# A change to a kernel

A Trainium2 kernel in raw Bass. Each change is traced through the code before it is run; then its result is given, and at the end why.

## The inputs

From the reference program:

~~~python
D_MODEL = 2048
BATCH = 1
SEQ = 512
DEPTH = 1
DEC_BATCH = 1
DEC_SEQ = 64
PAST_LEN = 128
CHUNK = 64
N_META = 16
HEAD_DIM = 64
MIX_WIDTH = D_MODEL
FOX_WIDTH = MIX_WIDTH // 2
SWA_WIDTH = MIX_WIDTH - FOX_WIDTH
N_FOX_HEADS = FOX_WIDTH // HEAD_DIM
N_SWA_HEADS = SWA_WIDTH // HEAD_DIM
N_SWA_KV = N_SWA_HEADS // 4
SWA_GROUP = N_SWA_HEADS // N_SWA_KV
SWA_KV_WIDTH = N_SWA_KV * HEAD_DIM
WINDOW = 128
WINDOW_CHUNKS = WINDOW // CHUNK
N_BUCKETS = 32
MAX_DISTANCE = 128
Q_BLOCK = 128
ALPHA = (2 * DEPTH) ** 0.25
BETA = (8 * DEPTH) ** -0.25
LN_EPS = 1e-5
NEG = -1e30
SCALE = HEAD_DIM ** -0.5
SPLIT_SIZES = (FOX_WIDTH, FOX_WIDTH, FOX_WIDTH, FOX_WIDTH, N_FOX_HEADS,
               SWA_WIDTH, SWA_KV_WIDTH, SWA_KV_WIDTH, SWA_WIDTH)
IN_COLS = sum(SPLIT_SIZES)
kernel_name = "hybrid_fox_swa_streaming_step"
_drawn_inputs = setup_inputs
def setup_inputs(seed: int = 0) -> dict:
    key = jax.random.key(seed)
    ks = jax.random.split(key, 16)
    swa_len = min(WINDOW, PAST_LEN)
    f32 = jnp.float32
    return {
        "x_prompt": jax.random.normal(ks[0], (BATCH, SEQ, D_MODEL), f32),
        "x_sample": jax.random.normal(ks[1], (DEC_BATCH, DEC_SEQ, D_MODEL), f32),
        "cache_fox_k": jax.random.normal(ks[2], (DEPTH, DEC_BATCH, PAST_LEN, N_FOX_HEADS, HEAD_DIM), f32),
        "cache_fox_v": jax.random.normal(ks[3], (DEPTH, DEC_BATCH, PAST_LEN, N_FOX_HEADS, HEAD_DIM), f32),
        "cache_fox_logf": jax.nn.log_sigmoid(2.0 + jax.random.normal(ks[4], (DEPTH, DEC_BATCH, PAST_LEN, N_FOX_HEADS), f32)),
        "cache_swa_k": jax.random.normal(ks[5], (DEPTH, DEC_BATCH, swa_len, N_SWA_KV, HEAD_DIM), f32),
        "cache_swa_v": jax.random.normal(ks[6], (DEPTH, DEC_BATCH, swa_len, N_SWA_KV, HEAD_DIM), f32),
        "meta_tokens": jax.random.normal(ks[7], (N_META, D_MODEL), f32),
        "w_in": jax.random.normal(ks[8], (DEPTH, D_MODEL, IN_COLS), f32) * D_MODEL ** -0.5,
        "b_forget": 2.0 + 0.5 * jax.random.normal(ks[9], (DEPTH, N_FOX_HEADS), f32),
        "swa_sinks": 0.5 * jax.random.normal(ks[10], (DEPTH, N_SWA_HEADS), f32),
        "rel_bias": 0.1 * jax.random.normal(ks[11], (N_BUCKETS, N_SWA_HEADS), f32),
        "w_out": jax.random.normal(ks[12], (DEPTH, MIX_WIDTH, D_MODEL), f32) * (MIX_WIDTH ** -0.5 * BETA),
        "ln_g": 1.0 + 0.05 * jax.random.normal(ks[13], (DEPTH, D_MODEL), f32),
        "ln_b": 0.02 * jax.random.normal(ks[14], (DEPTH, D_MODEL), f32),
    }
def setup_inputs(seed=0):
    import zlib
    import numpy as np
    out = dict(_drawn_inputs(seed))
    spreads = {}
    factors = {'cache_fox_k': 4.382,
     'cache_fox_v': 3.027,
     'cache_fox_logf': 8.0,
     'swa_sinks': 52.661,
     'rel_bias': 24.237,
     'ln_b': 2.793}
    for name, (base, spread) in spreads.items():
        noise = np.random.default_rng([zlib.crc32(name.encode()), seed]).standard_normal(out[name].shape)
        drawn = base * np.exp(spread * noise) if base else spread * noise
        out[name] = __import__('jax').numpy.asarray(drawn.astype(out[name].dtype))
    for name, factor in factors.items():
        out[name] = (out[name] * factor).astype(out[name].dtype)
    return out
~~~

## The kernel

This version passes the check below. Parts that the changes do not touch are left out, as marked.

~~~python
from contextlib import ExitStack
import numpy as np
import concourse.bass as bass
from concourse import mybir
F32 = mybir.dt.float32
F32R = mybir.dt.float32r
ALU = mybir.AluOpType
ACT = mybir.ActivationFunctionType
AX = mybir.AxisListType.X
P = 128
D_MODEL = 2048
SEQ, DEC_SEQ, PAST, N_META = 512, 64, 128, 16
HD, CHUNK = 64, 64
N_HEADS = 16
# ... lines 15 to 20 left out
KO = D_MODEL // P
WARM = 5
TOK = N_META + SEQ + DEC_SEQ
NQ = SEQ + DEC_SEQ
NEW = N_META + SEQ
C_LEN = NEW + PAST + DEC_SEQ
C_SAMPLE = NEW
KEYS = NEW + DEC_SEQ + PAST
FOX_PAIRS = SWA_PAIRS = N_HEADS // 2
# ... lines 30 to 35 left out
W_LEN = KO * P
X_CUTS = [0, 1, 2, 4, 6, 8, 10, 12, 14, 16]
X_PARTS = len(X_CUTS) - 1
MT = 5
NORM_CUTS = 4
REL = 384
# ... lines 42 to 55 stand in the diff
V_NEW, V_CACHE = 5, 6
def t5_bucket(rel):
    half, exact = N_BUCKETS // 2, N_BUCKETS // 4
# ... lines 59 to 136 left out
class Stretch:
# ... lines 138 to 140 left out
        self.kind, self.g, self.kvs = kind, g, kvs
        self.turn_before, self.keep, self.first = turn_before, keep, first
# ... lines 143 to 162 left out
    def duo(self, k):
        return self.d0 + k
    def after(self, k, u):
        return UNITS * (self.duo(k) - 1) + u + 1
# ... lines 167 to 192 left out
def build(nc, xT, w_all, w_ff, b_f, lf_cache, k_cache, v_cache, sinks, rel, keep_k, keep_v,
          x_p, x_s, ln_g, ln_b, y_p, y_s, fkT, fvT, lf_out, skT, svT, kept_k, kept_v):
    ctx = ExitStack()
    with ctx:
        place = [(nc.sbuf_base + 63) // 64 * 64]
        def sb(name, shape, dt, at=None):
            size = int(np.prod(shape[1:])) * 4
            if at is None:
                at = place[0]
                place[0] += (size + 31) // 32 * 32
            return nc.alloc_sbuf_tensor_at(name, shape, dt, offset=at)
        def sem(name):
            return ctx.enter_context(nc.semaphore(name))
        xh_at = place[0]
        x_at = place[0]
# ... lines 208 to 217 stand in the diff
        w_raw_at = place[0]
        w_raw = [sb(f"w_raw{i}", [P, W_LEN], F32) for i in range(2)]
        wh = [sb(f"wh{i}", [P, W_LEN], F32R) for i in range(2)]
# ... lines 221 to 223 left out
        x_raw = sb("x_raw", [P, KO, TOK], F32, at=place[0])
        tb_at = place[0]
        tb = sb("tb", [P, SLOTS, 2, N_META + SEQ], F32)
# ... lines 227 to 229 left out
        keys_at = place[0]
        assert keys_at == tb_at + KO // 2 * TOK * 4
# ... lines 232 to 234 left out
        first_part, diff_part, mid_part, last_part = (
            sb(n, [P, HALF], F32) for n in ("first_part", "diff_part", "mid_part", "last_part"))
        place[0] = max(place[0], tb_at + KO * TOK * 4)
        kT_at = place[0]
        kT = sb("kT", [P, TOK], F32)
        vT = sb("vT", [P, TOK], F32)
        pts = [sb("pt0", [P, 2, 4, P], F32), sb("pt1", [P, 2, 3, P], F32)]
        cbc_at = place[0]
        cbc = sb("cbc", [P, 2, C_LEN], F32)
# ... lines 244 to 249 left out
        cq = sb("cq", [P, 5, N_HEADS], F32)
        sink = sb("sink", [P, N_HEADS], F32)
# ... lines 252 to 256 left out
                                           for i in range(4))
        sink_pair, neg_sink, own_meta = (small[:, 24 + 2 * i:26 + 2 * i] for i in range(3))
# ... lines 259 to 269 stand in the diff
        early, late = slice(0, HALF), slice(HALF, TOK)
        A, B = slice(0, CUT_LEN), slice(CUT_LEN, 2 * CUT_LEN)
        FRONT, BACK = slice(0, 2 * CUT_LEN), slice(2 * CUT_LEN, W_LEN)
        for i, at in ((2, tb_at), (3, kT_at + 128)):
            wh.append(sb(f"wh{i}", [P, W_LEN], F32R, at=at))
            wl.append(sb(f"wl{i}", [P, W_LEN], F32R, at=at + 4 * W_LEN))
        rows_at = [x_at + KO * 2 * NQ * 4 + 4 * D_MODEL * i for i in range(3)] + [keys_at, keys_at + 4 * D_MODEL]
        rows = [sb(f"rows{m}", [P, D_MODEL], F32, at=at) for m, at in enumerate(rows_at)]
# ... lines 278 to 285 left out
        gain = sb("gain", [P, D_MODEL], F32, at=w_raw_at)
        shift = sb("shift", [P, D_MODEL], F32, at=w_raw_at + 4 * W_LEN)
# ... lines 288 to 293 stand in the diff
        mix_rows = nc.dram_tensor("mix_rows", [PAIRS, P, NQ], F32, kind="Internal").ap()
        x_loaded = [sem(f"x_loaded{i}") for i in range(X_PARTS)]
# ... lines 296 to 298 left out
        front_loaded = [sem("front_loaded0"), sem("front_loaded1")]
        back_loaded = [sem("back_loaded0"), sem("back_loaded1")]
# ... lines 301 to 306 stand in the diff
        back_high, back_low = [sem("back_high0"), sem("back_high1")], [sem("back_low0"), sem("back_low1")]
        right_high, right_low = sem("right_high"), sem("right_low")
# ... lines 309 to 313 left out
        unit_done = sem("unit_done")
# ... lines 315 to 320 left out
        gates_summed, gate_step, gate_exp = sem("gates_summed"), sem("gate_step"), sem("gate_exp")
        c_ready, c_stored, cq_turned, cq_ready = (sem(n) for n in ("c_ready", "c_stored", "cq_turned", "cq_ready"))
# ... lines 323 to 332 left out
        mix_loaded = [sem(f"mix_loaded{i}") for i in range(len(MIX_PARTS))]
# ... lines 334 to 408 left out
        def _(sp):
            for what, i in opening:
                if what == "x":
                    sp.dma_start(x_raw[:, x_part(i), :], xT[:, x_part(i), :]).then_inc(x_loaded[i], 16)
                elif i != 1:
                    slot, a = w_part(i)
                    sp.dma_start(w_raw[slot][:, a], w_all[slot, :, a]).then_inc(w_part_loaded[i], 16)
                if what == "x" and i == 1:
                    sp.dma_start(wff, w_ff).then_inc(wff_loaded, 16)
                if what == "x" and i == X_PARTS - 1:
                    for dst, src in ((gate_half(bf, 0), b_f), (gate_half(bf, 1), b_f), (lfc, lf_cache), (relT, rel),
                                     (sink[:], sinks.partition_broadcast(P))):
                        sp.dma_start(dst, src).then_inc(small_loaded, 16)
            def load_part(d, f, part, loaded):
                tile = 2 * d + f
                sp.dma_start(w_raw[f][:, part], w_all[bass.ds(tile, 1), :, part].rearrange("a p n -> p (a n)")
# ... lines 425 to 449 stand in the diff
                sp.dma_start(to, mix_rows[a:b].rearrange("a p n -> p a n")).then_inc(mix_loaded[i], 16)
            load_next_front(DUOS - 1, 1)
            load_next_front(DUOS - 1, 0)
            sp.wait_ge(unit_done, UNITS * (DUOS - 2) + 3)
            sp.wait_ge(mix_stored, 16 * (PAIRS - 3))
# ... lines 455 to 462 stand in the diff
            sp.wait_ge(v_stored, 16 * KV_SETS)
            load_mixed(4)
            def load_weights(t, slot):
                sp.wait_ge(w_high, 2 * t + 2)
                sp.wait_ge(w_low, 2 * t + 2)
                sp.dma_start(w_raw[slot][:], w_all[bass.ds(t + PROJ_TILES, 1)].rearrange("a p n -> p (a n)")
                             ).then_inc(w_loaded[slot], 16)
            with sp.Fori(1, OUT_TILES // 2) as j:
                load_weights(2 * j, 0)
                load_weights(2 * j + 1, 1)
            for i, (dst, src) in enumerate(((gain, ln_g), (shift, ln_b))):
                sp.wait_ge(w_high, 2 * (OUT_TILES + 1 + i))
                sp.wait_ge(w_low, 2 * (OUT_TILES + 1 + i))
                sp.dma_start(dst[:], src.partition_broadcast(P)).then_inc(norm_loaded, 16)
            for i, m in enumerate(last_order):
                for j in range(NORM_CUTS):
                    c = norm_cut(j)
                    sp.wait_ge(normed, NORM_CUTS * i + j + 1)
                    out = y_p[m * P:(m + 1) * P, c] if m < 4 else y_s[:, c]
                    sp.dma_start(out, rows[m][row_range(m), c]).then_inc(y_stored, 16)
            sp.wait_ge(y_stored, NORM_CUTS * 16 * MT)
        @block.gpsimd
        def _(pool):
# ... lines 486 to 510 left out
            def first_loads(st):
                pool.wait_ge(gates_summed, 1)
                pool.wait_ge(x_low, X_PARTS)
                nc.gpsimd.memset(gate_terms[0:GATE_ROWS, 0:2, :], 0.0).then_inc(z_cleared, 1)
# ... lines 515 to 530 stand in the diff
                nc.gpsimd.memset(k_low[0:HD, 1, :].bitcast(F32), 0.0).then_inc(zeros, 1)
                pool.dma_start(lf_out, lfT).then_inc(lf_stored, 16)
                pool.wait_ge(c_stored, 16)
                for head in range(2):
                    pool.dma_start(cbc[:, head, :], c_rows[head:head + 1, :].rearrange("a n -> (a n)")
# ... lines 536 to 548 left out
            def load_bias(g):
                for i, (a, b, lo, hi) in enumerate(((0, CHUNK, 0, 3 * CHUNK), (CHUNK, P, CHUNK, 2 * P))):
# ... lines 551 to 559 left out
            def run(st):
# ... lines 561 to 568 left out
                if kv is not None:
                    pool.wait_ge(corner_summed, st.duo(0))
                    pool.wait_ge(top_summed, st.duo(0))
# ... lines 572 to 621 left out
        def _(act):
            def weights_high(t, slot, half, free=None, split=False):
                raw = slot % 2
                if split:
                    act.wait_ge((front_loaded, back_loaded)[half][raw], 16 * DUOS)
                elif half == 0:
                    act.wait_ge(w_loaded[raw], 8 * (t - raw))
# ... lines 629 to 631 left out
                nc.scalar.activation(wh[slot][:, a], w_raw[raw][:, a], ACT.Copy).then_inc(w_high, 1)
            def front_parts(d, free):
                act.wait_ge(front_loaded[0], 16 * d)
                act.wait_ge(*free)
                nc.scalar.activation(wh[0][:, FRONT], w_raw[0][:, FRONT], ACT.Copy).then_inc(front_high, 1)
            def back_parts(d, f, free):
                act.wait_ge(back_loaded[f], 16 * d)
                act.wait_ge(*free)
                nc.scalar.activation(wh[f][:, BACK], w_raw[f][:, BACK], ACT.Copy).then_inc(back_high[f], 1)
            def seven_part(d, free):
                act.wait_ge(seven_made, d)
                act.wait_ge(*free)
                nc.scalar.activation(wh[1][:, B], w_sum[:, A], ACT.Copy).then_inc(seven_high, 1)
            def six_part(d, free):
                act.wait_ge(six_made, d)
                act.wait_ge(*free)
                nc.scalar.activation(wh[1][:, A], w_raw[0][:, A], ACT.Copy).then_inc(six_high, 1)
            def five_part(d, free):
                act.wait_ge(five_made, d)
                act.wait_ge(*free)
                nc.scalar.activation(wh[0][:, A], w_raw[1][:, A], ACT.Copy).then_inc(five_high, 1)
            def right_part(d, free):
                act.wait_ge(front_loaded[1], 16 * d)
                act.wait_ge(*free)
                nc.scalar.activation(wh[1][:, A], w_raw[1][:, B], ACT.Copy).then_inc(right_high, 1)
            def four_part(d):
                act.wait_ge(four_made, d)
                nc.scalar.activation(wh[1][:, B], w_sum[:, B], ACT.Copy).then_inc(four_high, 1)
            def keep_first(st, k):
                act.wait_ge(unit_done, st.after(k, 0))
                if st.first:
                    act.wait_ge(silu_done, 2)
                else:
                    act.wait_ge(bottom_summed, st.duo(k) - 1)
                nc.scalar.activation(first_part[:], ps[:, TOP, 0:HALF], ACT.Copy).then_inc(first_kept, 1)
            def evacuate(st, k, f, h):
# ... lines 668 to 672 left out
                act.wait_ge(summed, st.duo(k))
# ... lines 674 to 686 left out
                else:
                    for other, done in enumerate((k_high, k_doubled)):
                        for head in range(2):
                            nc.scalar.activation(k2[head_rows(head ^ other), head, first:first + width],
                                                 kT[head_rows(head), first:first + width], ACT.Copy).then_inc(done, 1)
            def keep_meta(src):
                return nc.scalar.activation(v_twice[:].rearrange("p (o n) -> p o n", o=2),
                                            src.rearrange("p (o n) -> p o n", o=1).broadcast_to([P, 2, N_META]), ACT.Copy)
            def cached_high(st):
                act.wait_ge(k_cached, 16 * st.kv + 16)
                for head in range(2):
                    for to in (head_rows(0), head_rows(1)):
                        ins = nc.scalar.activation(k2[to, head, TOK:], kc[head_rows(head), :], ACT.Copy)
                ins.then_inc(kc_high, 1)
            def probabilities(st, i):
                tile, n = st.kind.TILES[i], 5 * st.g + i + 1
                act.wait_ge(max_ready, n)
                for head in range(2):
                    t, nm = tb[:, i % SLOTS, head, 0:st.kind.keys(tile)], neg_max[:, i % 3, head:head + 1]
# ... lines 706 to 710 left out
            def scale_rows(st, i):
                act.wait_ge(recip_done, 5 * st.g + i + 1)
                first = N_META if st.kind.meta(st.kind.TILES[i]) else 0
                for head in range(2):
                    row = tb[:, i % SLOTS, head, first:st.kind.keys(st.kind.TILES[i])]
                    nc.scalar.activation(row, row, ACT.Copy, scale=recip[:, i % 3, head:head + 1]).then_inc(scaled, 1)
            def keep_turned(st, i):
# ... lines 718 to 723 left out
                ins = nc.scalar.activation(pts[i % 2][:, :, 0:n, :], st.turned_of_both(ps, n), ACT.Copy)
                if st.kind.meta(tile):
                    ins = nc.scalar.activation(pt_meta[0:2 * N_META, i % 2, :], st.turn_meta_out(ps, n), ACT.Copy)
                ins.then_inc(turned_read, 1)
            def opening_splits(st):
                slot, a = w_part(1)
                act.dma_start(w_raw[slot][:, a], w_all[slot, :, a]).then_inc(w_part_loaded[1], 16)
                for what, i in opening:
                    if what == "x":
                        act.wait_ge(x_loaded[i], 16)
                        nc.scalar.activation(xh[:, x_part(i), :], x_raw[:, x_part(i), :], ACT.Copy
                                             ).then_inc(x_high, 1)
                    else:
                        slot, a = w_part(i)
# ... lines 738 to 749 stand in the diff
                    ins = nc.scalar.activation(gate_half(e, h), ps[HD * h + 32:HD * h + 32 + N_HEADS, O_BANK + h, 0:HALF],
                                               ACT.Copy)
                ins.then_inc(gates_joined, 1)
                seven_part(1, (passed, 2))
                six_part(1, (passed, 2))
                for h, done in enumerate((v_read, v_first)):
# ... lines 756 to 758 left out
                    nc.scalar.activation(vT[:, h * HALF:(h + 1) * HALF], ps[:, h, 0:HALF], ACT.Copy).then_inc(done, 1)
                back_parts(1, 0, (projected[1], 1))
                act.wait_ge(sum_made, 4)
                nc.scalar.activation(xh[:, first_x, late], x_raw[:, first_x, late], ACT.Copy).then_inc(sum_high, 1)
                act.wait_ge(gate_step, 2)
                nc.scalar.activation(e, az, ACT.Exp, scale=-1.0).then_inc(gate_exp, 1)
                for h in range(2):
                    act.wait_ge(projected[h], 2)
# ... lines 767 to 774 stand in the diff
                    act.wait_ge(mix_loaded[part], 16)
                else:
                    act.wait_ge(gated, 2 * ko + 2)
                nc.scalar.activation(mix_parts[:, ko, 0:NQ], mix_source(ko), ACT.Copy).then_inc(mix_high, 1)
            def run(st):
                if st.first:
                    opening_splits(st)
                for s in range(st.end + 1):
                    k, u = divmod(s, UNITS)
# ... lines 784 to 790 left out
                    if inside:
                        d, last = st.duo(k), st.last and k == len(st.duos) - 1
                        if u == 1:
                            keep_first(st, k)
# ... lines 795 to 800 stand in the diff
                            four_part(d)
                        if u == 6:
                            evacuate(st, k, 0, 0)
                        if u == 7 and not last:
                            front_parts(d + 1, (unit_done, st.after(k, 6)))
                        if u == 10:
                            evacuate(st, k, 1, 0)
                        if u == 11 and not last:
                            seven_part(d + 1, (unit_done, st.after(k, 10)))
                            six_part(d + 1, (unit_done, st.after(k, 7)))
                        if u == 13:
                            evacuate(st, k, 0, 1)
                            if not last:
                                back_parts(d + 1, 0, (unit_done, st.after(k, 12)))
                        if u == 7 and last:
                            weights_high(0, 0, 0, (unit_done, st.after(k, 6)), True)
                        if u == 13 and last:
                            weights_high(0, 0, 1, (unit_done, st.after(k, 12)), True)
                        if last and u in (11, 12):
                            act.wait_ge(unit_done, st.after(k, 10))
# ... lines 821 to 830 left out
            def join_sample(summed, bank):
                act.wait_ge(out_summed, summed)
                nc.scalar.activation(sample_high[P - DEC_SEQ:, :], ps[0:DEC_SEQ, bank, :], ACT.Copy
# ... lines 834 to 836 left out
            with act.Fori(1, NT - 1) as nt:
# ... lines 838 to 855 left out
        def _(dve):
            def weights_low(t, slot, half, free=None, split=False):
                dve.wait_ge(w_high, 2 * t + half + 5)
                a = slice(half * (W_LEN // 2), (half + 1) * (W_LEN // 2))
                nc.vector.tensor_tensor(wl[slot][:, a], w_raw[slot % 2][:, a], wh[slot][:, a].bitcast(F32),
                                        ALU.subtract).then_inc(w_low, 1)
            def low_of(low, raw, high, done):
                nc.vector.tensor_tensor(low, raw, high.bitcast(F32), ALU.subtract).then_inc(done, 1)
# ... lines 864 to 869 left out
            def make_seven(d, free):
                dve.wait_ge(front_loaded[1], 16 * d)
                dve.wait_ge(*free)
                nc.vector.tensor_tensor(w_sum[:, A], w_raw[1][:, A], w_raw[1][:, B], ALU.add).then_inc(seven_made, 1)
            def make_five(d):
                dve.wait_ge(front_loaded[0], 16 * d)
                dve.wait_ge(seven_made, d)
                nc.vector.tensor_tensor(w_raw[1][:, A], w_raw[1][:, A], w_raw[0][:, A], ALU.add).then_inc(five_made, 1)
            def make_six(d):
                dve.wait_ge(five_made, d)
                dve.wait_ge(front_low, d)
                nc.vector.tensor_tensor(w_raw[0][:, A], w_raw[0][:, A], w_sum[:, A], ALU.add).then_inc(six_made, 1)
            def make_four(d, free):
                dve.wait_ge(six_low, d)
                dve.wait_ge(*free)
                nc.vector.tensor_tensor(w_sum[:, B], w_raw[0][:, A], w_raw[0][:, B], ALU.add).then_inc(four_made, 1)
# ... lines 886 to 902 left out
            def take_six(st, k):
                dve.wait_ge(first_kept, st.duo(k))
                dve.wait_ge(unit_done, st.after(k, 1))
                if k:
                    dve.wait_ge(silu_done, 2 * st.pair + 2)
                nc.vector.tensor_tensor(diff_part[:], ps[:, SIDE, 0:HALF], first_part[:], ALU.subtract).then_inc(diff_made, 1)
            def take_seven(st, k):
                dve.wait_ge(unit_done, st.after(k, 2))
                dve.wait_ge(diff_made, st.duo(k))
                nc.vector.tensor_tensor(mid_part[:], ps[:, BOTTOM, 0:HALF], diff_part[:], ALU.add).then_inc(mid_made, 1)
            def take_five(st, k):
                dve.wait_ge(unit_done, st.after(k, 6))
                dve.wait_ge(mid_made, st.duo(k))
# ... lines 916 to 920 left out
            def join(st, k, f, h):
# ... lines 922 to 928 left out
                dve.wait_ge(unit_done, st.after(k, last))
# ... lines 930 to 1022 left out
            def reciprocals(st, i):
# ... lines 1024 to 1031 left out
                if st.kind.meta(st.kind.TILES[i]):
                    dve.wait_ge(recip_done, n)
                    nc.vector.tensor_tensor(tb_meta[:, i % SLOTS, :].rearrange("p (h n) -> p h n", h=2),
                                            tb[:, i % SLOTS, :, 0:N_META],
                                            rc.rearrange("p (h o) -> p h o", o=1).broadcast_to([P, 2, N_META]), ALU.mult
                                            ).then_inc(meta_scaled, 1)
            def gate_heads(place_of, g):
                for i, (tile, first, width) in enumerate(((0, 0, SEQ), (4, SEQ, DEC_SEQ))):
# ... lines 1040 to 1055 left out
            def opening_splits(st):
                nc.vector.memset(vT[:, 0:3 * P], 0.0).then_inc(warm_ready, 1)
                nc.vector.memset(ones, 1.0).then_inc(ones_made, 1)
                for what, i in opening:
                    if what == "x":
                        dve.wait_ge(x_high, i + 1)
                        nc.vector.tensor_tensor(xl[:, x_part(i), :], x_raw[:, x_part(i), :],
                                                xh[:, x_part(i), :].bitcast(F32), ALU.subtract).then_inc(x_low, 1)
                    else:
# ... lines 1065 to 1069 left out
                        nc.vector.tensor_tensor(wl[slot][:, a], w_raw[slot][:, a], wh[slot][:, a].bitcast(F32),
                                                ALU.subtract).then_inc(w_quarter_low if i < 2 else w_low, 1)
                blocks = [x_raw[:, ko, columns] for ko in (first_x, second_x) for columns in (early, late)]
                x11, x21, x12, x22 = blocks
                nc.vector.tensor_tensor(raw7[:], x21, x11, ALU.subtract).then_inc(sum_made, 1)
# ... lines 1075 to 1101 stand in the diff
                dve.wait_ge(small_loaded, 5 * 16)
                for h in range(2):
                    ins = nc.vector.scalar_tensor_tensor(
                        out=gate_half(z, h), in0=ps[HD * h:HD * h + N_HEADS, O_BANK + h, 0:HALF],
                        scalar=gate_half(bf, h), in1=gate_half(e, h), op0=ALU.add, op1=ALU.add)
                ins.then_inc(gate_step, 1)
                dve.wait_ge(gate_step, 1)
                nc.vector.scalar_tensor_tensor(out=az, in0=z, scalar=-1.0, in1=z, op0=ALU.mult,
                                               op1=ALU.max).then_inc(gate_step, 1)
            def gate_ones():
                dve.wait_ge(gate_exp, 1)
                nc.vector.tensor_scalar(u1, e, 1.0, None, ALU.add).then_inc(gate_step, 1)
                dve.wait_ge(gate_step, 3)
                nc.vector.tensor_scalar(wk, u1, -1.0, 1e-30, ALU.add, ALU.max).then_inc(gate_step, 1)
            def gate_reciprocals():
                dve.wait_ge(gate_step, 4)
                nc.vector.reciprocal(wk, wk).then_inc(gate_step, 1)
# ... lines 1119 to 1125 stand in the diff
                                               op1=ALU.mult).then_inc(gate_step, 1)
                dve.wait_ge(gate_step, 7)
                for h in range(2):
                    ins = nc.vector.scalar_tensor_tensor(out=lfT[:, h * HALF:(h + 1) * HALF], in0=gate_half(z, h),
                                                         scalar=0.0, in1=gate_half(wk, h), op0=ALU.min, op1=ALU.subtract)
                ins.then_inc(gate_step, 1)
            def gate_sums():
                dve.wait_ge(gate_step, 8)
                dve.wait_ge(ones_made, 1)
                for i, (out, src, start) in enumerate((
                        (cT[:, 0:NEW], lfT[:, 0:NEW], 0.0), (cT[:, TOK:], lfc, 0.0),
                        (cT[:, NEW:TOK], lfT[:, NEW:], cT[:, C_LEN - 1:]))):
                    if i == 2:
                        dve.wait_ge(c_ready, 2)
# ... lines 1140 to 1145 stand in the diff
                                      ).then_inc(cq_ready, 1)
                nc.vector.tensor_copy(cq[0:DEC_SEQ, 4, :], ps[0:DEC_SEQ, O_BANK, 64:80]).then_inc(cq_ready, 1)
                dve.wait_ge(cq_ready, 2)
            def mixed_low(ko):
                dve.wait_ge(mix_high, ko + 1)
                for to, first, last in ((LOW, 0, SEQ), (NQ, SEQ, NQ)):
                    ins = nc.vector.tensor_tensor(mix_parts[:, ko, to:to + last - first], mix_source(ko)[:, first:last],
                                                  mix_parts[:, ko, first:last].bitcast(F32), ALU.subtract)
                ins.then_inc(mix_low, 1)
            def run(st):
# ... lines 1156 to 1159 left out
                for s in range(st.end + 1):
                    k, u = divmod(s, UNITS)
# ... lines 1162 to 1188 left out
                    if s == st.out_at:
                        gate_heads(st.value_place, st.g)
                    if inside:
# ... lines 1192 to 1197 stand in the diff
                        if u == 5:
                            back_parts(d, 1)
                        if u == 6:
                            four_part(d)
                        if not last:
                            if u == 8:
                                front_parts(d + 1)
                            if u == 9:
                                make_seven(d + 1, (unit_done, st.after(k, 7)))
# ... lines 1207 to 1223 left out
                    if st.kv is not None and s == st.cached_at:
                        dve.wait_ge(kc_high, st.kv + 1)
                        for head in range(2):
# ... lines 1227 to 1235 stand in the diff
                        if s == GATES_TURNED_AT + 1:
                            keep_gates()
                    if st.final:
# ... lines 1239 to 1245 left out
            def add_residual(nt, i, m, bank):
                dve.wait_ge(out_summed, MT * nt + i + 1)
                row = at_column_tile(m, nt)
                if m == MT - 1:
                    dve.wait_ge(sample_joined, nt + 1)
                    high = sample_high[P - DEC_SEQ:, :]
                    nc.vector.tensor_tensor(high, high, ps[row_range(m), bank, :], ALU.add).then_inc(sample_added, 1)
                    dve.wait_ge(sample_added, nt + 1)
                    nc.vector.scalar_tensor_tensor(out=row, in0=row, scalar=ALPHA, in1=high, op0=ALU.mult,
# ... lines 1255 to 1265 left out
            with dve.Fori(1, NT - 1) as nt:
# ... lines 1267 to 1280 left out
            for i, m in enumerate(last_order):
# ... lines 1282 to 1289 left out
                for j in range(NORM_CUTS):
                    c = norm_cut(j)
                    nc.vector.scalar_tensor_tensor(out=rows[m][r, c], in0=rows[m][r, c], scalar=moments[r, m, 0:1],
                                                   in1=gain[r, c], op0=ALU.subtract,
# ... lines 1294 to 1304 left out
        def _(pe):
            def plain(f, h, tile, bank, chunks, n_first=2 * CUT):
                first, width = span(tile, h)
                for ko in chunks:
                    w = slice(ko * P, (ko + 1) * P)
                    for i, (a, b) in enumerate(((wh, xh), (wh, xl), (wl, xh))):
                        ins = nc.tensor.matmul(ps[:, bank, result(tile, h)], a[f][:, w], b[:, ko, first:first + width],
                                               start=(ko == n_first and i == 0), stop=(ko == KO - 1 and i == 2))
                return ins
            def block_product(bank, weights, x, start, stop):
                (high, low), (x_high_part, x_low_part) = weights, x
                for j in range(CUT):
                    w = slice(j * P, (j + 1) * P)
                    for i, (a, b) in enumerate(((high, x_high_part), (high, x_low_part), (low, x_high_part))):
                        ins = nc.tensor.matmul(ps[:, bank, 0:HALF], a[:, w], b[:, j, :], start=(start and j == 0 and i == 0),
                                               stop=(stop and j == CUT - 1 and i == 2))
# ... lines 1321 to 1326 stand in the diff
                d, duo = st.duo(k), st.duos[k]
                if u == 0:
# ... lines 1329 to 1333 left out
                    ins = block_product(TOP, of_tile(0, A), of_x(first_x, early), True, True)
                elif u == 1:
                    if st.first:
# ... lines 1337 to 1344 stand in the diff
                    else:
                        pe.wait_ge(bottom_summed, d - 1)
                    pe.wait_ge(seven_low, d)
                    ins = block_product(BOTTOM, of_tile(1, B), (sum7_high, sum7_low), True, True)
                elif u == 3:
                    pe.wait_ge(first_kept, d)
                    ins = block_product(TOP, of_tile(0, B), of_x(second_x, early), True, False)
# ... lines 1352 to 1382 stand in the diff
                    if i == 0 or i > X_PARTS - 3:
                        return ()
                    return range(x_part(i).start // 2, KO // 2 if i == X_PARTS - 3 else x_part(i).stop // 2)
                def gate_products(two):
                    for h in range(2):
                        for odd in range(2):
                            ko, to = 2 * two + odd, HD * h + 32 * odd
                            ins = nc.tensor.matmul(ps[to:to + N_HEADS, O_BANK + h, 0:HALF], wff[:, ko, :],
                                                   x_raw[:, ko, h * HALF:(h + 1) * HALF],
                                                   start=(two == 0), stop=(two == KO // 2 - 1), tile_position=(0, to))
                    return ins
                def some(k, h, chunks):
                    for ko in chunks:
                        ins = plain(k, h, "vg"[k], 2 * k + h, range(ko, ko + 1), 0)
                        if ko == KO - 1:
                            ins.then_inc(projected[h], 1)
                        elif ko == 2 * CUT - 1 and h == 1:
# ... lines 1400 to 1404 left out
                for i in range(X_PARTS):
# ... lines 1406 to 1412 left out
                    if i == X_PARTS - 3:
                        ins.then_inc(gates_summed, 1)
                    pe.wait_ge(x_low, i + 1 if i < X_PARTS - 3 else X_PARTS)
                    for k in range(2):
                        if chunks.start == 0:
                            pe.wait_ge(w_quarter_low, k + 1)
                        elif chunks.start % 4 == 0 and chunks.start <= KO // 2:
                            pe.wait_ge(w_low, 2 * (chunks.start // 8) + k + 1)
# ... lines 1421 to 1423 left out
                for h in range(2):
                    some(1, h, range(x_part(X_PARTS - 2).start, KO))
# ... lines 1426 to 1502 left out
            def turn_values(st):
# ... lines 1504 to 1508 left out
                else:
                    pe.wait_ge(top_summed, st.duo(0))
# ... lines 1511 to 1518 left out
            def out_group(tile, slot, ko, m, bank):
# ... lines 1520 to 1524 left out
                else:
                    high, low = (mix_parts[:, ko, a:a + P] for a in (m * P, LOW + m * P))
# ... lines 1527 to 1531 left out
            def out_chunk_waits(t, ko):
                if ko % 2 == 0:
                    pe.wait_ge(w_low, 2 * t + ko % 4 // 2 + 5)
                pe.wait_ge(mix_low, ko + 1)
            def out_step(s):
                for i in range(GROUPS * s, GROUPS * (s + 1)):
# ... lines 1538 to 1541 left out
                    if ko == 0:
                        m = (0, 2, 3, 4, 1)[m]
                        if m < 2:
                            pe.wait_ge((top_summed, bottom_summed)[m], DUOS - 1)
# ... lines 1546 to 1655 left out
    ins, args = {}, {}
# ... lines 1657 to 1678 left out
~~~

## The check

Each version is built for the chip and then run in the instruction-level simulator with its race detector on. The run must end, and the outputs must be finite and agree with the reference within bounds. A version can fail by a data race, a semaphore race, a deadlock, NaN or inf, wrong values, a read of memory that it has not written, or a refusal by the build. The simulator fills memory that was never written with NaN and refuses most reads of bytes that still belong to an earlier tile. The race detector takes semaphore waits and drains, with what follows from them, as order. Queue order serves between TensorE's matmuls and transposes, except in the row-tile case below; on another engine it does not order a compute instruction's write after an earlier compute instruction's read, whatever the distance. It also counts as data races, when nothing orders them, two engines on one PSUM bank and 32-partition quadrant, reads included; two matmuls from different row tiles of one tiling mode into one bank and quadrant; and two Pool instructions in which different Q7 cores both read or both write the same 16 partitions, the cores being counted from each operand's start partition. A wait on an engine's compute instruction covers its earlier compute instructions. Most reads of SBUF or PSUM bytes last written under another tensor's name are refused, padding included.

## Change 1, to the kernel above

~~~diff
--- before.py
+++ after.py
@@ -42,14 +42,15 @@
 SLOTS = 2
 UNITS = 15
 DUOS = PROJ_TILES // 2
-CUT = KO // 4
+CUT = 3 * KO // 8
+REST = (KO - 2 * CUT) // 2
 CUT_LEN = CUT * P
 HALF = TOK // 2
 GATES_TURNED_AT, V_FIRST_AT = 11, 14
 GATE_ROWS = 80
 BIAS_COPIES = FOX_PAIRS
 RAW = 12
-MIX_PARTS = [(0, 2), (2, 5), (5, 8), (8, 12), (12, 14)]
+MIX_PARTS = [(0, 2), (2, 6), (6, 9), (9, 12), (12, 14)]
 GROUPS = 4
 OUT_STEPS = KO * MT // GROUPS
 TILE_STEPS = OUT_STEPS // 4
@@ -208,10 +209,11 @@
         xh = sb("xh", [P, KO, TOK], F32R)
         xl = sb("xl", [P, KO, TOK], F32R)
         sums_at = place[0]
-        sum7_high, sum7_low, sum6_high, sum6_low, sum3_high, sum3_low = (
-            sb(f"sum{n}", [P, CUT, HALF], F32R) for n in ("7_high", "7_low", "6_high", "6_low", "3_high", "3_low"))
-        raw7, raw6, raw3 = (sb(f"raw{n}", [P, CUT, HALF], F32, at=sums_at + 4 * CUT * HALF * (2 * i + 1))
-                            for i, n in enumerate((7, 6, 3)))
+        sum7_high, sum7_low = (sb(f"sum{n}", [P, CUT, HALF], F32R) for n in ("7_high", "7_low"))
+        sum_both = sb("sum_both", [P, 2, CUT, HALF], F32)
+        both_high, both_low = (sum_both[:, i, :, :].bitcast(F32R) for i in range(2))
+        raw7, raw6 = (sb(f"raw{n}", [P, CUT, HALF], F32, at=sums_at + 4 * CUT * HALF * (2 * i + 1))
+                      for i, n in enumerate((7, 6)))
         mix_parts = sb("mix_parts", [P, KO, 2 * NQ], F32R, at=x_at)
         mix_raw = sb("mix_raw", [P, RAW, NQ], F32, at=sums_at)
         LOW = SEQ + 2 * DEC_SEQ
@@ -259,11 +261,12 @@
         wff = pts[1][:, 0, 0:2, :].rearrange("p a (b c) -> p (a b) c", c=N_HEADS)
         bias_rows, relT, lfc = pts[0][0:16, 0, 0:3, :], pts[0][0:16, 1, 0, 0:32], pts[0][0:16, 1, 1, :]
         bias_rows = bias_rows.rearrange("p a b -> p (a b)")
-        gate_terms = sb("gate_terms", [P, 5, HALF], F32, at=keys_at)
-        z, e, u1, wk, az = (gate_terms[0:GATE_ROWS, i, :] for i in range(5))
+        gate_terms = sb("gate_terms", [P, 4, HALF], F32, at=tb_at + 2 * CUT * TOK * 4)
+        z, e, u1, az = (gate_terms[0:GATE_ROWS, i, :] for i in range(4))
+        wk = az
         def gate_half(terms, h):
             return terms[HD * h:HD * h + N_HEADS, :]
-        cT = sb("cT", [N_HEADS, C_LEN], F32, at=keys_at + 5 * TOK * 4)
+        cT = tb[0:16, 1, :, :].rearrange("p a b -> p (a b)")[:, 0:C_LEN]
         ones = cbc[0:16, 0, 0:TOK]
         lfT = tb[0:16, 0, :, :].rearrange("p a b -> p (a b)")[:, 0:TOK]
         first_x, second_x = slice(0, CUT), slice(CUT, 2 * CUT)
@@ -288,6 +291,7 @@
         ps = ctx.enter_context(nc.psum_tensor("ps", [P, 8, 512], F32))
         T_BANK, O_BANK = 4, 5
         TOP, BOTTOM, SIDE = 0, 1, 7
+        sum_rows = nc.dram_tensor("sum_rows", [2, P, 2 * CUT * HALF], F32, kind="Internal").ap()
         c_rows = nc.dram_tensor("c_rows", [N_HEADS, C_LEN], F32, kind="Internal").ap()
         rel_rows = nc.dram_tensor("rel_rows", [N_HEADS, REL], F32, kind="Internal").ap()
         rel_copies = nc.dram_tensor("rel_copies", [N_HEADS, P, REL], F32, kind="Internal").ap()
@@ -301,6 +305,7 @@
         w_loaded = [sem("w_loaded0"), sem("w_loaded1")]
         x_high, x_low = sem("x_high"), sem("x_low")
         z_cleared = sem("z_cleared")
+        sums_stored, six_loaded, three_loaded = sem("sums_stored"), sem("six_loaded"), sem("three_loaded")
         sum_made, sum_high, sum_low = sem("sum_made"), sem("sum_high"), sem("sum_low")
         w_high, w_low = sem("w_high"), sem("w_low")
         front_high, front_low = sem("front_high"), sem("front_low")
@@ -425,25 +430,40 @@
                              ).then_inc(loaded[f], 16)
             sp.wait_ge(w_quarter_low, 2)
             for f in range(2):
-                sp.wait_ge(w_low, f + 1)
+                sp.wait_ge(w_low, f + 3)
                 load_part(1, f, FRONT, front_loaded)
             for f in range(2):
-                sp.wait_ge(w_low, f + 3)
                 load_part(1, f, BACK, back_loaded)
+            sp.wait_ge(sum_low, 2)
+            sp.dma_start(sum_rows[0], sum_both[:].rearrange("p a b c -> p (a b c)")).then_inc(sums_stored, 16)
             sp.wait_ge(back_low[0], 1)
             load_part(2, 0, BACK, back_loaded)
+            sp.wait_ge(sum_low, 4)
+            sp.dma_start(sum_rows[1], sum_both[:].rearrange("p a b c -> p (a b c)")).then_inc(sums_stored, 16)
+            sp.wait_ge(sums_stored, 32)
             def load_next_front(d, f):
                 sp.wait_ge(*((four_made, d) if f == 0 else (right_low, d)))
                 load_part(d + 1, f, FRONT, front_loaded)
             def load_next_back(d):
                 sp.wait_ge(back_low[1], d)
                 load_part(d + 1, 1, BACK, back_loaded)
-            with sp.Fori(1, DUOS - 1) as d:
+            def load_sums(i, used, loaded):
+                sp.wait_ge(unit_done, used)
+                sp.dma_start(sum_both[:].rearrange("p a b c -> p (a b c)"), sum_rows[i]).then_inc(loaded, 16)
+            def load_three(d):
+                load_sums(1, UNITS * (d - 1) + 2, three_loaded)
+            def load_duo(d):
                 load_next_front(d, 1)
                 load_next_front(d, 0)
                 load_next_back(d)
+                load_sums(0, UNITS * (d - 1) + 8, six_loaded)
                 sp.wait_ge(back_low[0], d + 1)
                 load_part(d + 2, 0, BACK, back_loaded)
+            load_duo(1)
+            with sp.Fori(2, DUOS - 1) as d:
+                load_three(d)
+                load_duo(d)
+            load_three(DUOS - 1)
             def load_mixed(i):
                 a, b = MIX_PARTS[i]
                 to = mix_raw[:, a:b, :] if b <= RAW else mix_late[:, a - RAW:b - RAW, :]
@@ -455,8 +475,8 @@
             load_mixed(0)
             load_next_back(DUOS - 1)
             load_mixed(1)
+            sp.wait_ge(unit_done, UNITS * (DUOS - 2) + 8)
             load_mixed(2)
-            sp.wait_ge(unit_done, UNITS * (DUOS - 2) + 8)
             load_mixed(3)
             sp.wait_ge(mix_stored, 16 * (PAIRS - 2))
             sp.wait_ge(k_stored, 16 * KV_SETS)
@@ -515,16 +535,15 @@
                 bias_table()
                 pool.wait_ge(bias_made, 1)
                 pool.dma_start(rel_rows, bias_rows).then_inc(bias_stored, 16)
-                pool.wait_ge(sum_made, 4)
+                pool.wait_ge(sum_low, 4)
                 nc.gpsimd.memset(q2[:, 2 * NQ:].bitcast(F32), 0.0).then_inc(zeros, 1)
-                pool.wait_ge(sum_low, 4)
                 nc.gpsimd.memset(pt_meta[:], 0.0).then_inc(zeros, 1)
                 pool.dma_start(kc[:], k_cache[0]).then_inc(k_cached, 16)
                 pool.wait_ge(v_read, 1)
                 pool.wait_ge(v_first, 1)
                 pool.dma_start(fvT[0:P, :], vT[:]).then_inc(v_stored, 16)
                 pool.wait_ge(c_ready, 3)
-                pool.dma_start(c_rows, cT[:]).then_inc(c_stored, 16)
+                pool.dma_start(c_rows, cT).then_inc(c_stored, 16)
                 pool.wait_ge(zeros, 3)
                 nc.gpsimd.memset(k_low[HD:P, 0, :].bitcast(F32), 0.0).then_inc(zeros, 1)
                 pool.wait_ge(zeros, 4)
@@ -738,12 +757,10 @@
                         act.wait_ge(w_part_loaded[i], 16)
                         nc.scalar.activation(wh[slot][:, a], w_raw[slot][:, a], ACT.Copy
                                              ).then_inc(w_quarter_high if i < 2 else w_high, 1)
-                for i, (high, raw) in enumerate(((sum7_high, raw7), (sum6_high, raw6))):
+                for i, (high, raw) in enumerate(((sum7_high[:], raw7), (both_high, raw6))):
                     act.wait_ge(sum_made, i + 1)
-                    nc.scalar.activation(high[:], raw[:], ACT.Copy).then_inc(sum_high, 1)
+                    nc.scalar.activation(high, raw[:], ACT.Copy).then_inc(sum_high, 1)
                 front_parts(1, (passed, 1))
-                act.wait_ge(sum_made, 3)
-                nc.scalar.activation(sum3_high[:], raw3[:], ACT.Copy).then_inc(sum_high, 1)
                 act.wait_ge(z_cleared, 1)
                 act.wait_ge(gates_summed, 1)
                 for h in range(2):
@@ -767,8 +784,13 @@
                     a = result("g", h)
                     nc.scalar.activation((first_part, diff_part)[h][:, a], ps[:, 2 + h, a], ACT.Tanh, scale=0.5
                                          ).then_inc(silu_tanh, 1)
-                act.wait_ge(gate_step, 3)
-                nc.scalar.activation(az, u1, ACT.Ln).then_inc(gate_exp, 1)
+                act.wait_ge(gate_step, 4)
+                nc.scalar.activation(u1, u1, ACT.Ln).then_inc(gate_exp, 1)
+            def last_sum(st):
+                act.wait_ge(sum_made, 3)
+                act.wait_ge(unit_done, st.after(0, 1))
+                act.wait_ge(sums_stored, 16)
+                nc.scalar.activation(both_high, x_raw[:, first_x, early], ACT.Copy).then_inc(sum_high, 1)
             def mixed_high(ko):
                 if ko < PAIRS - 2:
                     part = [a <= ko < b for a, b in MIX_PARTS].index(True)
@@ -795,6 +817,8 @@
                             five_part(d, (unit_done, st.after(k, 0)))
                         if u == 2:
                             right_part(d, (unit_done, st.after(k, 1)))
+                        if st.first and u == 2:
+                            last_sum(st)
                         if u == 3:
                             back_parts(d, 1, (projected[1], 2) if st.first else (unit_done, st.after(k, -1)))
                         if u == 5:
@@ -1075,27 +1099,26 @@
                 dve.wait_ge(sum_made, 1)
                 nc.vector.tensor_tensor(raw6[:], x22, raw7[:], ALU.subtract).then_inc(sum_made, 1)
                 dve.wait_ge(sum_made, 2)
-                nc.vector.tensor_tensor(raw3[:], x12, raw6[:], ALU.subtract).then_inc(sum_made, 1)
+                dve.wait_ge(gates_summed, 1)
+                nc.vector.tensor_tensor(x11, x12, raw6[:], ALU.subtract).then_inc(sum_made, 1)
                 dve.wait_ge(sum_made, 3)
-                for i, (low, raw, high) in enumerate(((sum7_low, raw7, sum7_high), (sum6_low, raw6, sum6_high))):
+                for i, (low, raw, high) in enumerate(((sum7_low[:], raw7, sum7_high[:]), (both_low, raw6, both_high))):
                     dve.wait_ge(sum_high, i + 1)
-                    low_of(low[:], raw[:], high[:], sum_low)
+                    low_of(low, raw[:], high, sum_low)
                 front_parts(1)
                 make_seven(1, (passed, 2))
                 make_five(1)
                 make_six(1)
                 seven_part(1)
                 six_part(1)
+                gate_inputs()
                 nc.vector.tensor_tensor(x21, x21, x22, ALU.subtract).then_inc(sum_made, 1)
-                gate_inputs()
-                dve.wait_ge(sum_high, 3)
-                low_of(sum3_low[:], raw3[:], sum3_high[:], sum_low)
                 gate_ones()
                 back_parts(1, 0)
                 for h in range(2):
                     silu(st, h, (first_part, diff_part)[h], ps[:, 2 + h, :])
                 dve.wait_ge(sum_made, 4)
-                dve.wait_ge(sum_high, 4)
+                dve.wait_ge(sum_high, 3)
                 low_of(xl[:, first_x, late], x_raw[:, first_x, late], xh[:, first_x, late], sum_low)
             def gate_inputs():
                 dve.wait_ge(gates_joined, 1)
@@ -1119,7 +1142,7 @@
             def gate_logs():
                 dve.wait_ge(gate_step, 5)
                 dve.wait_ge(gate_exp, 2)
-                nc.vector.scalar_tensor_tensor(out=wk, in0=az, scalar=1e-30, in1=wk, op0=ALU.max,
+                nc.vector.scalar_tensor_tensor(out=wk, in0=u1, scalar=1e-30, in1=wk, op0=ALU.max,
                                                op1=ALU.mult).then_inc(gate_step, 1)
                 dve.wait_ge(gate_step, 6)
                 nc.vector.scalar_tensor_tensor(out=wk, in0=wk, scalar=1.0, in1=e, op0=ALU.min,
@@ -1140,6 +1163,9 @@
                     n = out.shape[1]
                     nc.vector.tensor_tensor_scan(out, ones[:, 0:n], src, start, ALU.mult,
                                                  ALU.add).then_inc(c_ready, 1)
+            def last_sum():
+                dve.wait_ge(sum_high, 4)
+                low_of(both_low, x_raw[:, first_x, early], both_high, sum_low)
             def keep_gates():
                 dve.wait_ge(cq_turned, 1)
                 nc.vector.tensor_copy(cq[:, 0:4, :], ps[:, O_BANK, 0:64].rearrange("p (a b) -> p a b", b=16)
@@ -1192,6 +1218,8 @@
                         d, last = st.duo(k), st.last and k == len(st.duos) - 1
                         if u == 2:
                             five_part(d)
+                        if st.first and u == 3:
+                            last_sum()
                         if u == 4:
                             right_part(d)
                             make_four(d, (unit_done, st.after(k, 2)))
@@ -1227,9 +1255,8 @@
                             ins = keys_low(kc[:], head, slice(TOK, KEYS))
                         ins.then_inc(kc_split, 1)
                     if st.first:
-                        if s == 3:
+                        if s == 5:
                             gate_reciprocals()
-                        if s == 5:
                             gate_logs()
                         if s == 7:
                             gate_sums()
@@ -1321,6 +1348,8 @@
                 return ins
             def of_tile(f, part):
                 return wh[f][:, part], wl[f][:, part]
+            def rest(i):
+                return range(2 * CUT + i * REST, 2 * CUT + (i + 1) * REST)
             def of_x(ko, columns):
                 return xh[:, ko, columns], xl[:, ko, columns]
             def unit(st, k, u):
@@ -1337,8 +1366,9 @@
                         pe.wait_ge(sum_low, 2)
                     else:
                         pe.wait_ge(side_summed, d - 1)
+                        pe.wait_ge(six_loaded, 16 * d - 16)
                     pe.wait_ge(six_low, d)
-                    ins = block_product(SIDE, of_tile(1, A), (sum6_high, sum6_low), True, True)
+                    ins = block_product(SIDE, of_tile(1, A), (both_high, both_low), True, True)
                 elif u == 2:
                     if st.first:
                         pe.wait_ge(v_first, 1)
@@ -1352,31 +1382,35 @@
                 elif u in (4, 5):
                     if u == 4:
                         pe.wait_ge(back_low[0], d)
-                    ins = plain(0, 0, duo[0], TOP, range((u - 2) * CUT, (u - 1) * CUT), None)
+                    ins = plain(0, 0, duo[0], TOP, rest(u - 4), None)
                 elif u == 6:
                     if st.first:
-                        pe.wait_ge(sum_low, 4)
+                        pe.wait_ge(sum_low, 3)
                     pe.wait_ge(mid_made, d)
                     pe.wait_ge(five_low, d)
                     ins = block_product(BOTTOM, of_tile(0, A), of_x(first_x, late), True, True)
                 elif u == 7:
+                    if st.first:
+                        pe.wait_ge(sum_low, 4)
+                    else:
+                        pe.wait_ge(three_loaded, 16 * d - 16)
                     pe.wait_ge(diff_made, d)
                     pe.wait_ge(right_low, d)
-                    ins = block_product(SIDE, of_tile(1, A), (sum3_high, sum3_low), True, False)
+                    ins = block_product(SIDE, of_tile(1, A), (both_high, both_low), True, False)
                 elif u in (8, 9):
                     if u == 8:
                         pe.wait_ge(back_low[1], d)
-                    ins = plain(1, 0, duo[1], SIDE, range((u - 6) * CUT, (u - 5) * CUT), None)
+                    ins = plain(1, 0, duo[1], SIDE, rest(u - 8), None)
                 elif u == 10:
                     pe.wait_ge(corner_summed, d)
                     pe.wait_ge(four_low, d)
                     ins = block_product(TOP, of_tile(1, B), of_x(second_x, late), True, False)
                 elif u in (11, 12):
-                    ins = plain(0, 1, duo[0], TOP, range((u - 9) * CUT, (u - 8) * CUT), None)
+                    ins = plain(0, 1, duo[0], TOP, rest(u - 11), None)
                 else:
                     if u == 13:
                         pe.wait_ge(under_made, d)
-                    ins = plain(1, 1, duo[1], BOTTOM, range((u - 11) * CUT, (u - 10) * CUT), 2 * CUT)
+                    ins = plain(1, 1, duo[1], BOTTOM, rest(u - 13), 2 * CUT)
                 ins.then_inc(unit_done, 1)
             def opening_products():
                 def ahead(i):
~~~

### Trace

1. The hunks, in order.
- Constants: `CUT` 4→6, `REST` = 2, so `A` = 0:768, `B` = 768:1536, `FRONT` = 0:1536, `BACK` = 1536:2048; `MIX_PARTS` recut.
- Sums: `sum6` and `sum3` share `sum_both` (F32, viewed as F32R); `raw3` goes.
- `gate_terms` has 4 columns and moves; `wk = az`; `cT` moves into `tb` slot 1.
- New DRAM `sum_rows`; semaphores `sums_stored`, `six_loaded`, `three_loaded`.
- SP: later `w_low` wait, two stores, reloads per duo, duo 1 peeled, `load_mixed(2)` later.
- Pool: one `sum_low` 4 wait; `cT` is a view.
- ACT: the `sum3` copy becomes `last_sum`; `Ln` in place on `u1`.
- DVE: third sum written into `x11`; `last_sum` at u = 3; `gate_reciprocals` at s = 5.
- PE: `rest(i)` ranges; new waits in units 1 and 7, a lowered one in unit 6.

2. Sums area. Before 6×4×296×4 = 28416 B, after 4×7104 = 28416 B. `raw7` at +7104 is `sum7_low`; `raw6` at +21312 is `sum_both[:, 1]`. Does the first store read bytes under the name `raw6`? `low_of(both_low, raw6, both_high)` rewrites all 7104 B as `sum_both` and raises `sum_low` to 2, which `sp.wait_ge(sum_low, 2)` awaits. `w_sum` is declared in lines left out, so the SBUF total cannot be formed.

3. Chunks. `rest(0)` = 12..13, `rest(1)` = 14..15; the block products cover 0..11 with columns 0:1536. Unit 13 starts at `ko == 2 * CUT` = 12, and `stop` falls at 15 in units 5, 9, 12, 14. All 16 chunks are covered once.

4. Opening weights. `FRONT` now reaches into the second half of `w_raw`. `sp.wait_ge(w_low, f + 3)` gives 3 and 4, the values PE itself uses for chunk 8 (`2 * (8 // 8) + k + 1`). The `BACK` loads lose their waits but are issued behind `w_low` 4. `passed` moves to ko = 11, in part (10, 12), still before the tail that starts at `X_CUTS[7]` = 12, so `front_parts(1, (passed, 1))` follows the reads of columns 0:1536.

5. Counts. `sum_high`: 1 sum7, 2 sum6, 3 `xh` late, 4 `last_sum`. `sum_low`: 1, 2, 3 `xl` late, 4 `last_sum`. DVE waits `sum_high` 3 and 4; PE waits `sum_low` 2, 3, 4 in units 1, 6, 7. Each semaphore has one engine as its source, and the values agree.

6. `x11` overwritten. Earlier readers: the ACT and DVE splits and the `raw7` subtraction, covered by `sum_made` 2, and `gate_products`. The last is closed by the new `dve.wait_ge(gates_summed, 1)`, which also precedes the `x21` write. The gate products read `x_raw` and `wff` only, and the waits on DVE ahead of them in PE's queue are met by DVE's opening loop and memsets, ahead of its `gates_summed` wait, so no cycle with DVE shows.

7. `last_sum`. ACT rewrites `both_high` after `unit_done` 2 (unit 1's read) and `sums_stored` 16 (the store's read). Can 16 be met by a mix of two stores? The Trainium skill, "DMA: Bandwidth & Descriptors", warns of that for two DMAs in flight on one semaphore. The second store waits `sum_low` 4, which follows `sum_high` 4, which follows ACT's wait. Only one is in flight. DVE's `both_low` write inherits both orders through `sum_high` 4.

8. Reloads. The out phase waits `top_summed` at `DUOS - 1` and `front_loaded` 16×`DUOS` belongs to out tile 0, so duos run 1..`DUOS - 1`.
- d = 1: `sums_stored` 32, then the six load after `unit_done` 8; `six_loaded` 16; PE duo 2 waits 16×2−16 = 16.
- d = 2: three load after `unit_done` 17 (unit 1 of duo 2), `three_loaded` 16, PE unit 7 waits 16; six load after 23, value 32.
- d = 3: waits 32 and 38; values 32 and 48.
- Last: `load_three(DUOS - 1)` gives 16(`DUOS` − 2), the value PE asks for.
Each load is issued after a unit that waited for the previous load, so the writes to `sum_both` are ordered. The front loads that ACT needs at u = 7 are issued before the `+ 8` wait; no cycle.

9. `mix_raw`. A pair is 2304 B. Pairs 0..5 end at 13824, inside the `sum7` pair (14208), free at `unit_done` +3. Pair 6 ends at 16128, in `sum_both`; `load_mixed(2)` now stands behind `+ 8`. The steps that call `mixed_high` are left out.

10. `gate_terms` at `tb_at` + 28416, 4736 B: `x_raw` chunks 12 and 13, outside the sums' chunks 0..11. Its memset follows `gates_summed` 1 and `x_low` 9. It ends at 33152, below the old end of `cT` (18944 + 11840 + 2880 = 33664). The `k_low` memsets come after `c_ready` 3, hence after `gate_step` 8. The tensors declared at `keys_at` are left out.

11. Aliases. `az` is read by `Exp` (`gate_exp` 1); `gate_ones` waits for that before writing `wk`. `Ln` overwrites `u1` after `gate_step` 4, the `wk` operation that read it. `gate_logs` reads `u1` after `gate_exp` 2. `gate_step` 4 is raised in DVE's opening and needs only ACT's earlier `Exp`.

12. `lfT` (bytes 0..2368) and `cT` (4224..7104) lie over `x_raw` chunks 0..2, which DVE's `last_sum` reads at u = 3. Is this a write after a read on one engine with no wait? The reciprocal is now issued at s = 5, after `last_sum`, and `dve.wait_ge(gate_step, 5)` on it covers the earlier read. ACT's read is covered by `sum_high` 4. `cT` is written under `tb` before `c_ready` 3, which the store awaits. The score writes into `tb` slot 1 are left out.

13. Pool. `q2`, `pt_meta` and `kc` are first written behind `sum_low` 4, the last read of `x_raw`. That value now arrives at DVE step 3, which in the printed lines needs `sum_high` 4 and nothing from Pool.

14. Legality. The new DMAs are F32 to F32 with contiguous rows of 14208 B, so no cast is involved; the same skill page ties casts, including any float32r destination, to GpSimd. The reloaded bits are those ACT and DVE wrote through the F32R views. On a float32r matmul operand last written by a float32 DMA, the Trainium skill does not say; this point stays open.

15. Weighing. No printed line gives a race, a cycle, a stale read or a wrong sum. The open risks are a build refusal, over the DMA-written F32R operand or a grown `w_sum`, then an overlap at `keys_at`; all rest on unseen matter. The riskiest new access is the `lfT` write over `x11`, closed by `dve.wait_ge(gate_step, 5)` after the moved reciprocal. The forecast is a pass.

Verdict before the run: it passes the check (chance of passing: 60 in 100).

### Result

The version passed the check. It also gave the right result on a Trainium2 chip.

## Why change 1 passed

A near version read memory that it had not written, or went out of bounds:

~~~text
RuntimeError: Attempt to read data for sbuf tensor both_copy_54 (id: 11) accessed memory that's potentially conflicting with
  - sum_both_53 (line 204, 
~~~

From that version to this one:

~~~diff
--- before.py
+++ after.py
@@ -211,7 +211,6 @@
         sums_at = place[0]
         sum7_high, sum7_low = (sb(f"sum{n}", [P, CUT, HALF], F32R) for n in ("7_high", "7_low"))
-        sum_both = sb("sum_both", [P, 2, CUT, HALF], F32R)
-        both_copy = sb("both_copy", [P, 2 * CUT * HALF], F32, at=sums_at + 8 * CUT * HALF)
-        both_high, both_low = sum_both[:, 0, :, :], sum_both[:, 1, :, :]
+        sum_both = sb("sum_both", [P, 2, CUT, HALF], F32)
+        both_high, both_low = (sum_both[:, i, :, :].bitcast(F32R) for i in range(2))
         raw7, raw6 = (sb(f"raw{n}", [P, CUT, HALF], F32, at=sums_at + 4 * CUT * HALF * (2 * i + 1))
                       for i, n in enumerate((7, 6)))
@@ -437,9 +436,9 @@
                 load_part(1, f, BACK, back_loaded)
             sp.wait_ge(sum_low, 2)
-            sp.dma_start(sum_rows[0], both_copy[:]).then_inc(sums_stored, 16)
+            sp.dma_start(sum_rows[0], sum_both[:].rearrange("p a b c -> p (a b c)")).then_inc(sums_stored, 16)
             sp.wait_ge(back_low[0], 1)
             load_part(2, 0, BACK, back_loaded)
             sp.wait_ge(sum_low, 4)
-            sp.dma_start(sum_rows[1], both_copy[:]).then_inc(sums_stored, 16)
+            sp.dma_start(sum_rows[1], sum_both[:].rearrange("p a b c -> p (a b c)")).then_inc(sums_stored, 16)
             sp.wait_ge(sums_stored, 32)
             def load_next_front(d, f):
@@ -451,5 +450,5 @@
             def load_sums(i, used, loaded):
                 sp.wait_ge(unit_done, used)
-                sp.dma_start(both_copy[:], sum_rows[i]).then_inc(loaded, 16)
+                sp.dma_start(sum_both[:].rearrange("p a b c -> p (a b c)"), sum_rows[i]).then_inc(loaded, 16)
             def load_three(d):
                 load_sums(1, UNITS * (d - 1) + 2, three_loaded)
~~~

The rule that decides the case is the check's own: most reads of SBUF or PSUM bytes last written under another tensor's name are refused. The most exposed place is the round trip of the shared sums through `sum_rows`. The change declares one F32 tensor, `sum_both`, and takes `both_high` and `both_low` as `.bitcast(F32R)` views of it. ACT and DVE therefore write, and SP's DMA reads, under one name.

The bytes at `sums_at` + 21312 are first written as `raw6`. `low_of(both_low, raw6, both_high)` rewrites all 7104 of them as `sum_both`, and the first store stands behind `sp.wait_ge(sum_low, 2)`.

The near version declared `sum_both` as F32R and laid a second tensor, `both_copy`, over it at `sums_at + 8 * CUT * HALF` = +14208. Its message names that pair: a read of `both_copy_54` conflicting with `sum_both_53`. The instruction is not named; it is likely the first store, `sp.dma_start(sum_rows[0], both_copy[:])`, which reads bytes last written as `sum_both`. The addresses and the waits are the same in both versions, so the refusal concerns names; no chip run of the near version is shown.

The single tensor also keeps the DMAs F32 to F32. The Trainium skill, "DMA: Bandwidth & Descriptors", ties a float32r destination to a cast, which only GpSimd issues.

The trace in hindsight. The forecast was right. Step 2 decided it, asking whether the first store reads bytes under the name `raw6` and closing with `sp.wait_ge(sum_low, 2)`; step 15 ranked the `lfT` write higher.

Step 13 says too much with "nothing from Pool": ACT reaches `last_sum` only behind its opening `act.wait_ge(z_cleared, 1)`, which Pool's memset raises. Pool issues that memset before its wait on `sum_low` 4, so no cycle follows and the conclusion stands.

Step 8 inferred the duo range 1..`DUOS - 1` from two waits. Step 4 rested on the left-out increment of `passed`; steps 10 and 13 on the left-out placing of `k_low`, `q2`, `pt_meta` and `kc`; steps 9 and 12 marked their gaps.

The pass settles the open doubts of steps 14 and 15: the build accepted the DMA-written F32R operand and the space, and no overlap at `keys_at` was reported. The chip run gave the right result.

To carry over. When a change moves engine-written SBUF bytes through a DMA at another dtype, check that the DMA reads them under the tensor name of their last writer. A `bitcast` view keeps the name; a second tensor placed with `at=` does not.
